# A change to a kernel

A Trainium2 kernel in raw Bass. Each change is traced through the code before it is run; then its result is given, and at the end why.

## The inputs

From the reference program:

~~~python
D_MODEL = 1024
BATCH = 1
SEQ = 256
DEPTH = 1
HEAD_DIM = 64
N_HEADS_MIX = D_MODEL // HEAD_DIM
N_FOX = N_HEADS_MIX // 2
N_MOBA = N_HEADS_MIX - N_FOX
FOX_W = N_FOX * HEAD_DIM
MOBA_W = N_MOBA * HEAD_DIM
IN_COLS = 3 * FOX_W + N_FOX + 3 * MOBA_W
FOX_Q_BLOCK = 128
MOBA_BLOCK = 256
MOBA_TOPK = 3
MOBA_Q_CHUNK = 16
N_BUCKETS = 32
MAX_DISTANCE = 128
N_MEM = 256
N_CROSS_HEADS = 4
CROSS_HEAD_DIM = D_MODEL // N_CROSS_HEADS
N_EXPERTS = 32
TOP_K = 4
D_EXPERT = D_MODEL
SWIGLU_LIMIT = 7.0
SWIGLU_ALPHA = 1.702
EXPERT_BLOCK = 128
DEEPNORM_ALPHA = (2 * DEPTH) ** 0.25
DEEPNORM_BETA = (8 * DEPTH) ** -0.25
LN_EPS = 1e-5
kernel_name = "fox_moba_hymba_deepnorm_moe"
_drawn_inputs = setup_inputs
def setup_inputs(seed: int = 0) -> dict:
    key = jax.random.key(seed)
    ks = jax.random.split(key, 24)
    D, L, F, E = D_MODEL, DEPTH, D_EXPERT, N_EXPERTS
    beta = DEEPNORM_BETA
    def nrm(k, shape, scale):
        return jax.random.normal(k, shape, jnp.float32) * scale
    col_scale = jnp.concatenate([
        jnp.ones((2 * FOX_W,), jnp.float32), jnp.full((FOX_W,), beta, jnp.float32),
        jnp.ones((N_FOX + 2 * MOBA_W,), jnp.float32), jnp.full((MOBA_W,), beta, jnp.float32)])
    return {
        "x": nrm(ks[0], (BATCH, SEQ, D), 1.0),
        "mem": nrm(ks[1], (BATCH, N_MEM, D), 1.0),
        "w_in": nrm(ks[2], (L, D, IN_COLS), D ** -0.5) * col_scale,
        "b_forget": 3.0 + nrm(ks[3], (L, N_FOX), 1.0),
        "w_mix_out": nrm(ks[4], (L, D, D), beta * D ** -0.5),
        "rel_bias": nrm(ks[5], (N_BUCKETS, N_MOBA), 0.5),
        "ln1_g": 1.0 + nrm(ks[6], (L, D), 0.02),
        "ln1_b": nrm(ks[7], (L, D), 0.02),
        "w_cq": nrm(ks[8], (L, D, D), D ** -0.5),
        "w_ck": nrm(ks[9], (L, D, D), D ** -0.5),
        "w_cv": nrm(ks[10], (L, D, D), beta * D ** -0.5),
        "w_co": nrm(ks[11], (L, D, D), beta * D ** -0.5),
        "ln2_g": 1.0 + nrm(ks[12], (L, D), 0.02),
        "ln2_b": nrm(ks[13], (L, D), 0.02),
        "w_router": nrm(ks[14], (L, D, E), D ** -0.5),
        "b_router": nrm(ks[15], (L, E), 0.01),
        "w_gate_up": nrm(ks[16], (L, E, D, 2 * F), beta * D ** -0.5),
        "b_gate_up": nrm(ks[17], (L, E, 2 * F), 0.01),
        "w_down": nrm(ks[18], (L, E, F, D), beta * F ** -0.5),
        "b_down": nrm(ks[19], (L, E, D), 0.01),
        "ln3_g": 1.0 + nrm(ks[20], (L, D), 0.02),
        "ln3_b": nrm(ks[21], (L, D), 0.02),
    }
def setup_inputs(seed=0):
    import zlib
    import numpy as np
    out = dict(_drawn_inputs(seed))
    spreads = {}
    factors = {'rel_bias': 2.713,
     'b_router': 20.811,
     'b_gate_up': 26.391,
     'b_down': 8.0,
     'ln3_g': 8.725,
     'ln3_b': 8.12}
    for name, (base, spread) in spreads.items():
        noise = np.random.default_rng([zlib.crc32(name.encode()), seed]).standard_normal(out[name].shape)
        drawn = base * np.exp(spread * noise) if base else spread * noise
        out[name] = __import__('jax').numpy.asarray(drawn.astype(out[name].dtype))
    for name, factor in factors.items():
        out[name] = (out[name] * factor).astype(out[name].dtype)
    return out
~~~

## The kernel

This version passes the check below. Parts that the changes do not touch are left out, as marked.

~~~python
import math
from contextlib import ExitStack
import numpy as np
import concourse.bass as bass
from concourse import mybir
P = 128
D = 1024
T = 256
TT = T // P
KD = D // P
HD = 64
NFOX = 8
NMOBA = 8
NH = NFOX + NMOBA
NPAIR = NH // 2
FW = NFOX * HD
NMEM = 256
NCH = 4
CHD = D // NCH
NE = 32
F = D
TOPK = 4
LIMIT = 7.0
SW_ALPHA = 1.702
ALPHA = 2.0 ** 0.25
EPS = 1e-5
NEG = -1e30
HALF = 512
CAP = 64
NBUCKETS, MAXDIST = 32, 128
XB = T // CAP - 1
NQ = NE * XB
MAXX = (T * TOPK) // CAP
NSTEP = NE + MAXX + 2
C_ID = 0
C_AID = C_ID + P
C_TRI = C_AID + P
C_ONE = C_TRI + P
C_STR = C_ONE + P
C_SEL = C_STR + P
C_MASK = C_SEL + P
# ... lines 42 to 44 left out
C_EID = C_IO32 + NE
C_BLK = C_EID + 1
C_EPS = C_BLK + 1
C_STK = C_EPS + 1
C_HM = C_STK + NE
NCONST = C_HM + P
BASE_PAIR = 6
GROUPS = ["qf", "kf", "vf", "qm", "km", "vm", "ck0", "ck1", "cv0", "wo0",
          "wo1", "cv1", "cq0", "cq1", "co0", "co1"]
GSLOTS = 6
CH = 6
GUC = 4
GUJ = KD // GUC
DNJ = KD // (CH - GUC)
SLOT = GUJ * 2 * F
ORDER = [4, 0, 1, 5, 6, 7, 8, 2, 3]
NSLOT = len(ORDER)
OPEN = 2 * NSLOT // CH
OPENING = ([(i, c) for i in range(2) for c in range(GUC)] + [(i, c) for i in range(2) for c in range(GUC, CH)]
           + [(e, c) for e in range(2, OPEN * 2) for c in range(CH)])
RINGED = OPEN * 2 * CH // NSLOT - OPEN * 2
FINAL = {(0, 0): 0, (0, 1): 1, (0, 2): 2, (0, 3): 3, (1, 0): 6, (1, 1): 7, (1, 2): 8, (1, 3): 4,
         (0, 4): 5, (0, 5): 0, (1, 4): 1, (1, 5): 2}
PIECES = [(4, 0, 2), (4, 2, 4), (5, 0, 2), (5, 2, 3), (5, 3, 4)]
def t5_bucket(n):
    exact = NBUCKETS // 2
    if n < exact:
        return n
    big = exact + int(np.float32(math.log(n / exact)) / np.float32(math.log(MAXDIST / exact)) * (NBUCKETS - exact))
    return min(big, NBUCKETS - 1)
# ... lines 75 to 100 left out
MIXER = [("a", 0), ("p", "qm", 0), ("a", 1), ("p", "km", 0), ("a", 2), ("p", "qm", 1), ("a", 3), ("p", "km", 1),
# ... lines 102 to 104 left out
CROSS = [("p", "cq0", 0), ("p", "cq0", 1), ("a", 0), ("p", "cq1", 0), ("a", 1), ("p", "cq1", 1), ("a", 2),
         ("a", 3), ("p", "cv1", 1), ("a", 4), ("a", 5)]
LAST_JOBS = [(4, ("co0", 0)), (5, ("co1", 0)), (6, ("co0", 1)), (7, ("rT", 0, 0)), (0, ("rT", 0, 1)),
# ... lines 108 to 141 left out
def hybrid_layer(nc, x, mem, w_in, b_forget, w_mix_out, rel_bias, ln1_g, ln1_b, w_cq, w_ck, w_cv, w_co,
# ... lines 143 to 145 left out
    ALU = mybir.AluOpType
    ACT = mybir.ActivationFunctionType
    AX = mybir.AxisListType.X
    JOB, USES = prefix_jobs()
    ctx = ExitStack()
    with ctx:
        ctx.enter_context(nc.allow_non_contiguous_dma("rows of weights, skewed and broadcast rows"))
        def sb(name, shape, dt=f32):
            return ctx.enter_context(nc.sbuf_tensor(name, shape, dt))
        def sem(name):
            return ctx.enter_context(nc.semaphore(name))
        ring = sb("ring", [P, CH, SLOT])
        K = sb("K", [P, NCONST])
# ... lines 159 to 168 left out
        L = sb("L", [P, 4, 512])
        PT = sb("PT", [P, 2, 512])
# ... lines 171 to 196 left out
        M = sb("M", [P, TT, NE])
# ... lines 198 to 200 left out
        E = sb("E", [P, TT, NE])
        gsum = sb("gsum", [P, TT, 2])
        RK = sb("RK", [P, TT, NSTEP])
        GT = sb("GT", [P, TT, NSTEP])
        SEL = sb("SEL", [P, NSTEP])
# ... lines 206 to 211 left out
        after = L[:, :, :].rearrange("p a b -> p (a b)")
# ... lines 213 to 215 left out
        S = after[:, 1024:1280].rearrange("p (t c) -> p t c", t=TT)
# ... lines 217 to 240 left out
        ysb = flat_v[:, 512:1536].rearrange("p (i n) -> p i n", i=2)
        rT = after[:, 0:1024].rearrange("p (k t) -> p k t", k=KD)
        gbuf = reg_k[:, 1024:1536]
        ubuf = reg_k[:, 1536:2048]
# ... lines 245 to 247 left out
        bank = [ctx.enter_context(nc.psum_tensor(f"bank{b}", [P, HALF], f32)) for b in range(8)]
        gate_ps, up_ps, xy_ps, tr_ps = bank[0], bank[1], bank[2], bank[3]
        acc = [[bank[4], bank[5]], [bank[6], bank[7]]]
        t5_dram = nc.dram_tensor("t5_rows", (NMOBA, 3 * P), f32).ap()
        c_dram = nc.dram_tensor("c_rows", (NFOX, T), f32).ap()
# ... lines 253 to 269 left out
        group_in = [sem(f"group_in{s}") for s in range(GSLOTS)]
        zeroed = sem("zeroed")
        dve_step = sem("dve_step")
        act_step = sem("act_step")
        fz_ready = sem("fz_ready")
        fl_ready = sem("fl_ready")
        logits_max = sem("logits_max")
        exp_done = sem("exp_done")
        rsum_ready = sem("rsum_ready")
        probs_ready = sem("probs_ready")
        c8_ready = sem("c8_ready")
        c_stored, c_in, decay_ready = sem("c_stored"), sem("c_in"), sem("decay_ready")
        xhat_act, nmr1_ready = sem("xhat_act"), sem("nmr1_ready")
        var_ready = sem("var_ready")
        std_ready = sem("std_ready")
        xhat_ready = sem("xhat_ready")
        gained = sem("gained")
        ln_out = sem("ln_out")
        gw_ready, gsum_ready = sem("gw_ready"), sem("gsum_ready")
        nmr_ready, xn_ready, gained2 = sem("nmr_ready"), sem("xn_ready"), sem("gained2")
        gained2_dve = sem("gained2_dve")
        x2_pool, x2_dve = sem("x2_pool"), sem("x2_dve")
        s_tile0_ready = sem("s_tile0_ready")
        ntop_ready = sem("ntop_ready")
        gexp_ready = sem("gexp_ready")
# ... lines 295 to 320 left out
        def wait_bank(eng, name):
            b, n = JOB[name]
            if n > 0:
                eng.wait_ge(evacuated[b], n)
        def wait_filled(eng, name):
            b, n = JOB[name]
            eng.wait_ge(filled[b], n + 1)
        def wait_evacuated(eng, name):
            b, n = JOB[name]
            eng.wait_ge(evacuated[b], n + 1)
        def B(name):
            return bank[JOB[name][0]]
        def fill(ins, name):
            ins.then_inc(filled[JOB[name][0]], 1)
        def evac(ins, name):
            ins.then_inc(evacuated[JOB[name][0]], 1)
        def group_tile(g):
            s = GROUPS.index(g) % GSLOTS
            return ring[:, s, :].rearrange("p (k n) -> p k n", n=HALF)
        def wait_group(eng, g):
            n = GROUPS.index(g)
            eng.wait_ge(group_in[n % GSLOTS], 16 * (n // GSLOTS + 1))
        FOX_BASE = {"qf": 0, "kf": FW, "vf": 2 * FW}
        MOBA_BASE = 3 * FW + NFOX
        MOBA = {"qm": MOBA_BASE, "km": MOBA_BASE + FW, "vm": MOBA_BASE + 2 * FW}
        def group_source(g):
            if g in FOX_BASE or g in MOBA:
                c = FOX_BASE[g] if g in FOX_BASE else MOBA[g]
                w = w_in[0][:, c:c + FW]
            else:
                w = {"ck": w_ck, "cv": w_cv, "wo": w_mix_out, "cq": w_cq, "co": w_co}[g[:2]][0]
                w = w[:, int(g[2]) * HALF:(int(g[2]) + 1) * HALF]
            return w.rearrange("(k p) n -> p k n", p=P)
        def chunk_source(e, c):
            if c < GUC:
                w = w_gate_up[0][bass.ds(e, 1), c * GUJ * P:(c + 1) * GUJ * P, :]
                return w.rearrange("o (p j) n -> p (o j) n", p=P)
            w = w_down[0][bass.ds(e, 1), (c - GUC) * DNJ * P:(c - GUC + 1) * DNJ * P, :]
            return w.rearrange("o (p j) n -> p (o j) n", p=P)
        def rows_of(flat, c):
            return flat.rearrange("p (j n) -> p j n", j=GUJ if c < GUC else DNJ)
        far = [reg_q[:, :], reg_bc[:, :, :, :].rearrange("p a k t -> p (a k t)"), reg_kv[:, :]]
        lent = reg_k[:, :].rearrange("p (j n) -> p j n", j=1)
        def slot_tile(n, c):
            s = ORDER[n % NSLOT]
            return rows_of(ring[:, s, :] if s < GSLOTS else far[s - GSLOTS], c)
# ... lines 367 to 397 left out
            def load_chunk(e, c, n):
                sp.dma_start(slot_tile(n, c), chunk_source(e, c)).then_inc(slot_in[n % NSLOT], 16)
            def load_half(n, j, arrived):
                e, c = OPENING[n]
                half = (GUJ if c < GUC else DNJ) // 2
                rows = slice(j * half, (j + 1) * half)
                sp.dma_start(slot_tile(n, c)[:, rows, :], chunk_source(e, c)[:, rows, :]).then_inc(arrived, 16)
            def wait_opening(n):
                e, c = OPENING[n]
                if e > 1:
                    wait_used(c, e + 1)
                elif c == GUC - 1:
                    sp.wait_ge(gu_done, e + 1)
                elif c == CH - 1:
                    sp.wait_ge(y_done, e + 1)
                else:
                    sp.wait_ge(chunks_used, e * (GUC - 1) + c + 1 if c < GUC else 2 * (GUC - 1) + e + 1)
            def wait_used(c, n):
                if c == GUC - 1:
                    sp.wait_ge(gu_done, n)
                elif c == CH - 1:
                    sp.wait_ge(y_done, n)
                else:
                    counted = c + 1 if c < GUC else c
                    sp.wait_ge(chunks_used, n * (CH - 2) + (counted - (CH - 2)))
# ... lines 423 to 485 left out
            def normalise(h, wid):
                pool.wait_ge(rsum_ready, h + 1)
                for tt, (a, b) in enumerate(wid):
                    last = nc.gpsimd.tensor_scalar(L[:, h % 4, a:b], L[:, h % 4, a:b],
                                                   rsums[:, h, tt:tt + 1], None, ALU.mult)
                last.then_inc(probs_ready, 1)
            def gain_and_bias(i, dst, tag):
                pool.wait_ge(ln_in[i], 32)
                for tt in range(TT):
                    wait_filled(pool, (tag, tt, 1))
                    nc.gpsimd.tensor_tensor(dst[:, tt, :], dst[:, tt, :], lng[i], ALU.mult).then_inc(gained, 1)
                    pool.wait_ge(gained, TT * i + tt + 1)
                    nc.gpsimd.tensor_tensor(dst[:, tt, :], dst[:, tt, :], lnb[i], ALU.add).then_inc(ln_out, 1)
# ... lines 499 to 532 left out
        def _(act):
            steps = [0]
            def chain(ins):
                steps[0] += 1
                ins.then_inc(act_step, 1)
                act.wait_ge(act_step, steps[0])
            def load_ln(i, g, b):
                act.dma_start(lng[i], g.to_broadcast([P, D])).then_inc(ln_in[i], 16)
                act.dma_start(lnb[i], b.to_broadcast([P, D])).then_inc(ln_in[i], 16)
            def copy(name, dst, src=None, scale=1.0):
                wait_filled(act, name)
                evac(nc.scalar.activation(dst, B(name)[:, :] if src is None else src, ACT.Copy, scale=scale), name)
            def two(name):
                return B(name)[:, :].rearrange("p (a t) -> p a t", a=2)
# ... lines 547 to 567 left out
            def evac_projection(g, j):
                if g == "qm":
                    copy((g, j), qT[:, 4 + 2 * j:6 + 2 * j, :], two((g, j)), HD ** -0.5)
                elif (g, j) == ("vm", 0):
                    copy((g, j), reg_v[:, 0, HALF:D])
                elif g[:2] == "cv":
                    c = int(g[2]) * HALF
                    copy((g, j), vc[:, j, c:c + HALF])
                elif g[:2] == "cq" and j == 0:
                    i = 4 * int(g[2])
                    copy((g, j), qcT[:, i:i + 2, :], B((g, j))[:, :].rearrange("p (a t) -> p a t", a=2), CHD ** -0.5)
            def exps(h, wid, src=None):
                act.wait_ge(logits_max, h + 1)
                for tt, (a, b) in enumerate(wid):
                    s = L[:, h % 4, a:b] if src is None else src[:, a:b]
                    last = nc.scalar.activation(L[:, h % 4, a:b], s, ACT.Exp, bias=negmax[:, h, tt:tt + 1],
                                                accum_out=psums[:, h, tt:tt + 1])
                return last
            for what, *n in MIXER:
# ... lines 587 to 593 left out
                if 0 <= s - 1 < NPAIR:
                    for h in (2 * (s - 1), 2 * (s - 1) + 1):
                        copy(("pt", h), probsT[h % 4], B(("pt", h))[:, 0:3 * P])
                if 0 <= s - 2 < NPAIR:
                    i = s - 2
                    copy(("o", i), oT[:, i, :], B(("o", i))[:, 0:T])
                if s < NPAIR:
                    for h in (2 * s, 2 * s + 1):
# ... lines 602 to 604 left out
            def std(i, tt):
                act.wait_ge(var_ready, TT * i + tt + 1)
                nc.scalar.activation(rstd[:, i, tt, 0:1], mv[:, i, tt, 1:2], ACT.Sqrt,
                                     bias=K[:, C_EPS:C_EPS + 1]).then_inc(std_ready, 1)
            def xT_copy(tag, i, tt):
                name = (tag, tt, 0)
                wait_filled(act, name)
                for k in range(4):
                    last = nc.scalar.activation(reg_b[:, k, tt * P:(tt + 1) * P], B(name)[:, k * P:(k + 1) * P],
                                                ACT.Identity, scale=lncol[:, i, k:k + 1], bias=lncol[:, i + 1, k:k + 1])
                evac(last, name)
# ... lines 616 to 625 left out
            for what, *n in CROSS:
# ... lines 627 to 632 left out
                if 0 <= s - 1 < NCH:
                    h = s - 1
                    if h >= 2:
                        wait_filled(act, ("co", h - 2))
                    copy(("cpt", h), PT[:, h % 2, :])
                if 0 <= s - 2 < NCH:
                    h = s - 2
                    copy(("co", h), ocT[:, 2 * h:2 * h + 2, :], B(("co", h))[:, :].rearrange("p (a t) -> p a t", a=2))
            act.wait_ge(ln_out, TT)
            load_ln(1, ln2_g, ln2_b)
# ... lines 643 to 645 left out
            def normalise(tt, half):
                cols = slice(half * HALF, (half + 1) * HALF)
                act.wait_ge(nmr_ready, tt + 1)
                nc.scalar.activation(x2[:, tt, cols], x1[:, tt, cols], ACT.Identity, scale=rstd[:, 1, tt, 1:2],
                                     bias=nmr[:, tt:tt + 1]).then_inc(xn_ready, 1)
            def four(name):
                return B(name)[:, :].rearrange("p (k t) -> p k t", k=4)
            std(1, 0)
            for half in range(2):
                normalise(0, half)
            copy(("rT", 0, 0), rT[:, 0:4, :], four(("rT", 0, 0)))
            copy(("rT", 1, 0), rT[:, 0:4, :], four(("rT", 1, 0)))
            std(1, 1)
            nc.scalar.activation(warm[:, 2:3], K[:, C_EPS:C_EPS + 1], ACT.Exp)
            act.wait_ge(ntop_ready, 1)
            for tt in range(TT):
                last = nc.scalar.activation(E[:, tt, :], lg[:, tt, :], ACT.Exp, bias=ntop[:, tt:tt + 1])
            last.then_inc(gexp_ready, 1)
            nc.scalar.activation(warm[:, 3:4], K[:, C_EPS:C_EPS + 1], ACT.Sigmoid)
            def evac_xgT(half, m):
                act.wait_ge((xgTa_done, xgTb_done)[half], m)
                nc.scalar.activation(xgT[:, 4 * half:4 * half + 4, :],
                                     (xy_ps, tr_ps)[half][:, :].rearrange("p (k c) -> p k c", k=4),
                                     ACT.Copy).then_inc((xgTa_sb, xgTb_sb)[half], 1)
            evac_xgT(0, 1)
            evac_xgT(1, 1)
            def pair(p, last=False):
                for i in range(2):
                    act.wait_ge(g_ready, p * 2 + (i + 1))
                    nc.scalar.activation(sig, gbuf, ACT.Sigmoid, scale=SW_ALPHA).then_inc(sig_ready, 1)
                    if i == 0:
                        act.wait_ge(sgT_done, p + 1)
                        nc.scalar.activation(SgT[:, :, :], xy_ps[:, :].rearrange("p (i t) -> p i t", i=2),
                                             ACT.Copy).then_inc(sgT_sb, 1)
                    elif not last:
                        evac_xgT(1, p + 2)
                        evac_xgT(0, p + 2)
                    act.wait_ge(hT_done, p * 2 + (i + 1))
                    nc.scalar.activation(hT_last if last and i == 1 else hT, tr_ps[:, :], ACT.Copy).then_inc(hT_sb, 1)
            act.wait_ge(x2_pool, 2)
            act.wait_ge(x2_dve, 2)
            load_ln(2, ln3_g, ln3_b)
            act.wait_ge(moe_zeroed, 1)
            act.dma_start(bdn[0:NE, :], b_down[0]).then_inc(bdn_in, 16)
            for i in range(2):
                act.wait_ge(g_ready, i + 1)
                nc.scalar.activation(sig, gbuf, ACT.Sigmoid, scale=SW_ALPHA).then_inc(sig_ready, 1)
                if i == 0:
                    act.wait_ge(sgT_done, 1)
                    nc.scalar.activation(SgT[:, :, :], xy_ps[:, :].rearrange("p (i t) -> p i t", i=2),
                                         ACT.Copy).then_inc(sgT_sb, 1)
                act.wait_ge(hT_done, i + 1)
                nc.scalar.activation(hT, tr_ps[:, :], ACT.Copy).then_inc(hT_sb, 1)
            evac_xgT(0, 2)
            evac_xgT(1, 2)
# ... lines 701 to 713 left out
            def normalise3(tt, half):
                std(2, tt)
                act.wait_ge(nmr3_ready, tt + 1)
                nc.scalar.activation(y3[:, 0, HALF:D] if tt == 0 else acc[tt][half][:, :], acc[tt][half][:, :], ACT.Identity,
                                     scale=rstd[:, 2, tt, 1:2], bias=nmr[:, tt:tt + 1]).then_inc(xhat3_ready, 1)
# ... lines 719 to 721 left out
        def _(dve):
            steps = [0]
            def chain(ins):
                steps[0] += 1
                ins.then_inc(dve_step, 1)
                dve.wait_ge(dve_step, steps[0])
            def copy(name, dst, src=None):
                wait_filled(dve, name)
                evac(nc.vector.tensor_copy(dst, B(name)[:, :] if src is None else src), name)
            def two(name):
                return B(name)[:, :].rearrange("p (a t) -> p a t", a=2)
# ... lines 733 to 759 left out
            def evac_projection(g, j):
                if g == "km":
                    copy((g, j), kT[:, 4 + 2 * j:6 + 2 * j, :], two((g, j)))
                elif (g, j) == ("vm", 1):
                    copy((g, j), reg_v[:, 1, HALF:D])
                elif g[:2] == "ck":
                    i = 4 * int(g[2]) + 2 * j
                    copy((g, j), kcT[:, i:i + 2, :], two((g, j)))
                elif g[:2] == "cq" and j == 1:
                    i = 4 * int(g[2]) + 2
                    wait_filled(dve, (g, j))
                    evac(nc.vector.tensor_scalar(qcT[:, i:i + 2, :], two((g, j)), CHD ** -0.5, None, ALU.mult), (g, j))
            def inverse_sums(h):
                dve.wait_ge(exp_done, h + 1)
                nc.vector.reciprocal(rsums[:, h, :], psums[:, h, :]).then_inc(rsum_ready, 1)
# ... lines 775 to 809 left out
            def residual_half(i, src, dst, name, tt, half):
                wait_filled(dve, name)
                cols = slice(half * HALF, (half + 1) * HALF)
                evac(nc.vector.scalar_tensor_tensor(out=dst[:, tt, cols], in0=src[:, tt, cols], scalar=ALPHA,
                                                    in1=B(name)[:, :], op0=ALU.mult, op1=ALU.add), name)
                wait_evacuated(dve, name)
                return nc.vector.bn_stats(stats[:, i, tt, half, :], dst[:, tt, cols])
            def variance(i, tt):
                nc.vector.bn_aggr(mv[:, i, tt, :], stats[:, i, tt, :, :].rearrange("p a b -> p (a b)")).then_inc(var_ready, 1)
            def inverse_std(i, tt):
                dve.wait_ge(var_ready, TT * i + tt + 1)
                dve.wait_ge(std_ready, TT * i + tt + 1)
                chain(nc.vector.reciprocal(rstd[:, i, tt, 1:2], rstd[:, i, tt, 0:1]))
# ... lines 823 to 870 left out
            dve.wait_ge(router_in, 32)
            name = ("gw", 0)
            wait_filled(dve, name)
            nc.vector.tensor_copy(gcol[:, :], B(name)[:, 0:NE])
            evac(nc.vector.tensor_tensor(brow[:, :], B(name)[:, NE:2 * NE], brow[:, :], ALU.add), name)
            wait_evacuated(dve, name)
            def scaled(tt):
                inverse_std(1, tt)
                chain(nc.vector.tensor_scalar(nmr[:, tt:tt + 1], mv[:, 1, tt, 0:1], rstd[:, 1, tt, 1:2], -1.0,
                                              ALU.mult, ALU.mult))
                nc.vector.scalar_tensor_tensor(out=lgb[:, tt, :], in0=gcol[:, :], scalar=nmr[:, tt:tt + 1], in1=brow[:, :],
                                               op0=ALU.mult, op1=ALU.add).then_inc(nmr_ready, 1)
            def rT_copy(tt):
                name = ("rT", tt, 1)
                copy(name, rT[:, 4:8, :], B(name)[:, :].rearrange("p (k t) -> p k t", k=4))
            def rpart_copy(tt):
                copy(("rpart", tt), rsb[:, tt, :], B(("rpart", tt))[:, 0:P])
            def logits(tt):
                name = ("router", tt)
                wait_filled(dve, name)
                dve.wait_ge(nmr_ready, tt + 1)
                evac(nc.vector.scalar_tensor_tensor(out=lg[:, tt, :], in0=B(name)[:, 0:NE], scalar=rstd[:, 1, tt, 1:2],
                                                    in1=lgb[:, tt, :], op0=ALU.mult, op1=ALU.add), name)
                wait_evacuated(dve, name)
                chain(nc.vector.max(top[:, tt, :], lg[:, tt, :]))
            def mask(tt):
                chain(nc.vector.max_index(topi[:, tt, :], top[:, tt, :], lg[:, tt, :]))
                chain(nc.vector.tensor_copy(topf[:, tt, :], topi[:, tt, :]))
                io32 = K[:, C_IO32:C_IO32 + NE]
                chain(nc.vector.tensor_tensor(eq4[:, tt, :, :],
                                              io32.rearrange("p (j e) -> p j e", j=1).to_broadcast([P, TOPK, NE]),
                                              topf[:, tt, 0:TOPK].rearrange("p (j e) -> p j e", e=1).to_broadcast([P, TOPK, NE]),
                                              ALU.is_equal))
                nc.vector.tensor_reduce(out=M[:, tt, :], in_=eq4[:, tt, :, :].rearrange("p j e -> p e j"), op=ALU.add,
                                        axis=AX).then_inc(mask_ready, 1)
            def ranks(tt):
                name = ("rank", tt)
                wait_filled(dve, name)
                dve.wait_ge(mask_ready, tt + 1)
                evac(nc.vector.tensor_tensor(RK[:, tt, 0:NE], B(name)[:, 0:NE], M[:, tt, :], ALU.mult), name)
                wait_evacuated(dve, name)
            dve.wait_ge(ln_out, TT)
            residual_half(1, x1, x1, ("co0", 0), 0, 0)
            chain(residual_half(1, x1, x1, ("co1", 0), 0, 1))
            variance(1, 0)
            scaled(0)
            residual_half(1, x1, x1, ("co0", 1), 1, 0)
            rT_copy(0)
            rpart_copy(0)
            logits(0)
            mask(0)
            io64 = K[:, C_IO64:C_IO64 + CAP]
            def places(dst, p, gates, tiles=range(TT)):
                for i in range(2):
                    for tt in tiles:
                        rk = RK[:, tt, bass.ds(p * 2 + i, 1)]
                        if gates:
                            last = nc.vector.tensor_scalar(
                                dst[:, tt, i * P:(i + 1) * P].rearrange("p (h c) -> p h c", h=2),
                                io64.rearrange("p (h c) -> p h c", h=1).to_broadcast([P, 2, CAP]), rk,
                                GT[:, tt, bass.ds(p * 2 + i, 1)], ALU.is_equal, ALU.mult)
                        else:
                            last = nc.vector.tensor_scalar(dst[:, tt, i * CAP:(i + 1) * CAP], io64, rk, None, ALU.is_equal)
                return last
            def select(i, step):
                nc.vector.tensor_scalar(bsel[:, i, :], K[:, C_HM:C_HM + P], SEL[:, bass.ds(step, 1)], None,
                                        ALU.mult).then_inc(bsel_ready, 1)
            ranks(0)
            places(S, 0, False, (0,)).then_inc(s_tile0_ready, 1)
            for i in range(2):
                select(i, i)
            chain(residual_half(1, x1, x1, ("co1", 1), 1, 1))
            variance(1, 1)
            rT_copy(1)
            scaled(1)
            rpart_copy(1)
            def gain2(half):
                cols = slice(half * HALF, (half + 1) * HALF)
                nc.vector.scalar_tensor_tensor(out=x2[:, 1, cols], in0=x1[:, 1, cols], scalar=mv[:, 1, 1, 0:1],
                                               in1=lng[1][:, cols], op0=ALU.subtract, op1=ALU.mult).then_inc(gained2_dve, 1)
            def scale_and_bias2(half):
                cols = slice(half * HALF, (half + 1) * HALF)
                dve.wait_ge(gained2_dve, half + 1)
                nc.vector.scalar_tensor_tensor(out=x2[:, 1, cols], in0=x2[:, 1, cols], scalar=rstd[:, 1, 1, 1:2],
                                               in1=lnb[1][:, cols], op0=ALU.mult, op1=ALU.add).then_inc(x2_dve, 1)
            dve.wait_ge(ln_in[1], 32)
            gain2(0)
            logits(1)
            nc.vector.tensor_scalar(ntop[:, :], top[:, :, 0], -1.0, None, ALU.mult).then_inc(ntop_ready, 1)
            mask(1)
            scale_and_bias2(0)
            ranks(1)
            places(S, 0, False, (1,)).then_inc(s_ready, 1)
            gain2(1)
            scale_and_bias2(1)
            dve.wait_ge(gexp_ready, 1)
            for tt in range(TT):
                last = nc.vector.scalar_tensor_tensor(out=E[:, tt, :], in0=E[:, tt, :], scalar=1.0, in1=M[:, tt, :],
                                                      op0=ALU.mult, op1=ALU.mult, accum_out=gsum[:, tt, 0:1])
            chain(last)
# ... lines 971 to 1015 left out
            swiglu(0, 0)
            places(S, 1, False).then_inc(s_ready, 1)
            swiglu(0, 1, acc[0])
            for i in range(2):
                dve.wait_ge(y_done, i + 1)
                nc.vector.tensor_copy(ysb[:, i, :], xy_ps[:, :]).then_inc(y_sb, 1)
                if i == 0:
                    places(Sg, 1, True).then_inc(sg_ready, 1)
            def pair(p, with_base=False):
                for i in range(2):
                    n1 = p * 2 + (i + 1)
                    swiglu(p, i)
                    if with_base and i == 0:
                        further_blocks()
                    if i == 0:
                        places(S, p + 1, False).then_inc(s_ready, 1)
                    else:
                        places(Sg, p + 1, True).then_inc(sg_ready, 1)
                    dve.wait_ge(y_done, n1)
                    nc.vector.tensor_copy(ysb[:, i, :], xy_ps[:, :]).then_inc(y_sb, 1)
# ... lines 1036 to 1041 left out
            for i in range(2):
                swiglu(p, i)
            places(S, p + 1, False).then_inc(s_ready, 1)
            places(Sg, p + 1, True).then_inc(sg_ready, 1)
            for i, ps in enumerate((xy_ps, tr_ps)):
# ... lines 1047 to 1054 left out
            def stats3(tt, half):
                return nc.vector.bn_stats(stats[:, 2, tt, half, :], acc[tt][half][:, :])
            def variance3(tt):
                nc.vector.bn_aggr(mv[:, 2, tt, :], stats[:, 2, tt, :, :].rearrange("p a b -> p (a b)")).then_inc(var_ready, 1)
            def scales3(tt):
                inverse_std(2, tt)
                nc.vector.tensor_scalar(nmr[:, tt:tt + 1], mv[:, 2, tt, 0:1], rstd[:, 2, tt, 1:2], -1.0,
                                        ALU.mult, ALU.mult).then_inc(nmr3_ready, 1)
            def gain3(tt, half):
                cols = slice(half * HALF, (half + 1) * HALF)
                nc.vector.scalar_tensor_tensor(out=acc[tt][half][:, :], in0=acc[tt][half][:, :], scalar=mv[:, 2, tt, 0:1],
                                               in1=lng[2][:, cols], op0=ALU.subtract, op1=ALU.mult).then_inc(gained3, 1)
            def scale_and_bias3(tt, half, n):
                cols = slice(half * HALF, (half + 1) * HALF)
                dve.wait_ge(gained3, n)
                nc.vector.scalar_tensor_tensor(out=y3[:, tt, cols], in0=acc[tt][half][:, :], scalar=rstd[:, 2, tt, 1:2],
                                               in1=lnb[2][:, cols], op0=ALU.mult, op1=ALU.add).then_inc(biased, 1)
# ... lines 1072 to 1079 left out
            variance3(1)
            dve.wait_ge(var_ready, TT * 2 + 2)
            dve.wait_ge(ln_in[2], 32)
            gain3(0, 0)
# ... lines 1084 to 1091 left out
        def _(pe):
            mm = nc.tensor.matmul
            def transposes(src, tag, j):
                name = (tag, j)
                wait_bank(pe, name)
                for tt in range(TT):
                    for a in range(2):
                        k = 2 * j + a
                        last = nc.tensor.transpose(B(name)[:, a * T + tt * P:a * T + (tt + 1) * P],
                                                   src[:, tt, k * P:(k + 1) * P], ident)
                fill(last, name)
# ... lines 1103 to 1142 left out
            def x_arrived(k):
                if k % 2 == 0:
                    wait_evacuated(pe, ("xT", k // 2))
                if k in (0, 2):
                    pe.wait_ge(first_in[k // 2], 16)
                elif k == 4:
                    wait_group(pe, "qf")
# ... lines 1150 to 1191 left out
            def heads_arrived(k):
                if k == 0 or k == NH // 2 - 1:
                    for i in range(NH // 2 - 1) if k == 0 else (k,):
                        wait_evacuated(pe, ("o", i))
# ... lines 1196 to 1265 left out
            def normed_arrived(tag):
                def arrived(k):
                    if k % 4 == 0:
                        for tt in range(TT):
                            wait_evacuated(pe, (tag, tt, k // 4))
                return arrived
# ... lines 1272 to 1313 left out
            def cross_arrived(k):
                if k % 2 == 0:
                    wait_evacuated(pe, ("co", k // 2))
            name = ("gw", 0)
            wait_bank(pe, name)
            pe.wait_ge(gsum_ready, 1)
            fill(mm(B(name)[:, 0:2 * NE], one, gsum2[:, :, :].rearrange("p s e -> p (s e)"), start=True, stop=True), name)
            def transpose_residual(tt, half):
                name = ("rT", tt, half)
                wait_bank(pe, name)
                wait_evacuated(pe, ("co" + str(half), tt))
                for j in range(4):
                    k = 4 * half + j
                    last = nc.tensor.transpose(B(name)[:, j * P:(j + 1) * P], x1[:, tt, k * P:(k + 1) * P], ident)
                fill(last, name)
            def router_part(tt, half):
                name = ("rpart", tt)
                if half == 0:
                    wait_bank(pe, name)
                wait_evacuated(pe, ("rT", tt, half))
                for j in range(4):
                    k = 4 * half + j
                    last = mm(B(name)[j * NE:(j + 1) * NE, 0:P], gbw[:, 0, k, :], rT[:, k, :],
                              start=(half == 0), stop=(half == 1), skip_group_check=True)
                if half == 1:
                    fill(last, name)
            def router(tt):
                name = ("router", tt)
                wait_bank(pe, name)
                wait_evacuated(pe, ("rpart", tt))
                fill(mm(B(name)[:, 0:NE], rsb[:, tt, :], K[:, C_STK:C_STK + NE], start=True, stop=True), name)
            def rank(tt):
                name = ("rank", tt)
                wait_bank(pe, name)
                if tt == 1:
                    mm(B(name)[:, 0:NE], one, M[:, 0, :], start=True, stop=False)
                pe.wait_ge(mask_ready, tt + 1)
                fill(mm(B(name)[:, 0:NE], tri, M[:, tt, :], start=(tt == 0), stop=True), name)
            def gather(half, tiles=range(TT)):
                for tt in tiles:
                    for j in range(4):
                        k = 4 * half + j
                        d = (k // GUJ) * GUJ * P + k % GUJ
                        last = mm((xy_ps, tr_ps)[half][:, j * P:(j + 1) * P], x2[:, tt, d:d + GUJ * (P - 1) + 1:GUJ],
                                  S[:, tt, :], start=(tt == 0 and j == 0), stop=(tt == TT - 1), skip_group_check=True)
                if TT - 1 in tiles:
                    last.then_inc((xgTa_done, xgTb_done)[half], 1)
            tokens_out("co0", 0, ocT, cross_arrived)
# ... lines 1362 to 1365 left out
            tokens_out("co1", 1, ocT, between={
                1: [lambda: router_part(0, 0), lambda: router_part(0, 1), lambda: transpose_residual(1, 0)],
                3: [lambda: router(0)],
                5: [lambda: router_part(1, 0)],
                6: [lambda: rank(0)]})
            transpose_residual(1, 1)
            wait_evacuated(pe, ("router", 0))
            wait_evacuated(pe, ("rank", 0))
            pe.wait_ge(s_tile0_ready, 1)
            pe.wait_ge(x2_pool, 2)
            gather(0, (0,))
            router_part(1, 1)
            router(1)
            gather(1, (0,))
            def base(p):
                pe.wait_ge(rep_ready, 1)
# ... lines 1382 to 1386 left out
                for tt in range(TT):
                    for half in range(2):
                        mm(acc[tt][half][:, :], K[:, C_AID:C_AID + P], x2[:, tt, half * HALF:(half + 1) * HALF],
                           start=False, stop=False, skip_group_check=True)
                pe.wait_ge(cand_ready, 1)
                mm(xy_ps[0:NQ, 0:1], K[0:NQ, C_STR:C_STR + NQ], cand[:, 1:2], start=True, stop=True).then_inc(pos_done, 1)
                pe.wait_ge(bdn_in, 16)
                pe.wait_ge(tab_sb, 1)
                for tt in range(TT):
                    for half in range(2):
                        mm(acc[tt][half][:, :], repT[:, 1, tt * P:(tt + 1) * P], bdn[0:NQ, half * HALF:(half + 1) * HALF],
                           start=False, stop=False, skip_group_check=True)
                pe.wait_ge(pq_ready, 1)
                for j in range(2):
# ... lines 1401 to 1405 left out
                mm(xy_ps[0:1, 6 * MAXX:6 * MAXX + 1], K[0:NQ, C_ONE:C_ONE + 1], cand[:, 1:2],
                   start=True, stop=True).then_inc(over_done, 1)
            def scatter(i, opens=False, tiles=range(TT)):
                for tt in tiles:
                    for half in range(2):
                        rows = slice(half * CAP, (half + 1) * CAP)
                        last = mm(acc[tt][half][:, :], SgT[rows, i, tt * P:(tt + 1) * P], ysb[rows, i, :],
                                  start=opens, stop=False, skip_group_check=True)
                    yield last
            def scattered(i, opens=False, tiles=range(TT)):
                for _ in scatter(i, opens, tiles):
                    pass
            def biases(n, i, banks=(gate_ps, up_ps)):
                if not (type(n) is int and n < 2):
                    pe.wait_ge(gu_read, n)
                pe.wait_ge(bsel_ready, n + 1)
                for g, ps in enumerate(banks):
                    rows = slice(g * 2 * NE, (g + 1) * 2 * NE)
                    mm(ps[:, :], bsel[rows, i, :], bgu[rows, :], start=True, stop=False, skip_group_check=True)
            def chunk(p, i, c, stage):
# ... lines 1426 to 1442 left out
                return slot_tile(n, c)
            def gate_up(p, i, stage, banks=(gate_ps, up_ps), behind={}):
                if i == 0:
                    pe.wait_ge(xgTa_sb, p + 1)
                opening = stage == "open" and type(p) is int and p == 0
                for n, k in enumerate([1, 0] + list(range(2, KD)) if opening and i == 0 else range(KD)):
                    if i == 0 and k == KD // 2:
                        pe.wait_ge(xgTb_sb, p + 1)
                    c, j = k // GUJ, k % GUJ
                    if n % GUJ == 0:
                        w = chunk(p, i, c, stage)
                    if opening and (i, k) == (0, 0):
                        pe.wait_ge(lent_in, 16)
                        w = lent
                    for ps, c0 in zip(banks, (0, F)):
                        for half in range(2):
                            col = c0 + half * HALF
                            last = mm(ps[half * CAP:(half + 1) * CAP, :], xgT[:, k, i * CAP:(i + 1) * CAP],
                                      w[:, j, col:col + HALF], start=False, stop=(k == KD - 1), skip_group_check=True)
                    if opening and (i, n) in ((0, 0), (0, 2)):
                        last.then_inc(opened, 1)
                    elif n % GUJ == GUJ - 1 and k < KD - 1:
                        last.then_inc(chunks_used, 1)
                        if c in behind:
                            behind[c]()
                last.then_inc(gu_done, 1)
            def transpose_h(n1):
                pe.wait_ge(h_ready, n1)
                for j in range(4):
                    last = nc.tensor.transpose(tr_ps[:, j * P:(j + 1) * P], ubuf[:, j:j + DNJ * (P - 1) + 1:DNJ], ident)
                last.then_inc(hT_done, 1)
# ... lines 1474 to 1482 left out
                    if j == DNJ - 1 and k < KD - 1:
                        last.then_inc(chunks_used, 1)
                if k == KD - 1:
                    last.then_inc(y_done, 1)
            def first_pair():
                def scatter_columns():
                    pe.wait_ge(sg_ready, 1)
                    for i in range(2):
                        for tt in range(TT):
                            done = nc.tensor.transpose(xy_ps[:, i * T + tt * P:i * T + (tt + 1) * P],
                                                       Sg[:, tt, i * P:(i + 1) * P], ident)
                    done.then_inc(sgT_done, 1)
                gate_up(0, 0, "open")
                biases(1, 1, acc[0])
                gate_up(0, 1, "open", acc[0], {0: scatter_columns, 1: lambda: transpose_h(1)})
                pe.wait_ge(sgT_sb, 1)
                pe.wait_ge(hT_sb, 1)
                down(0, 0, "open")
                transpose_h(2)
                pe.wait_ge(y_sb, 1)
                scattered(0, True)
                pe.wait_ge(s_ready, 2)
                gather(0)
                biases(2, 0)
                pe.wait_ge(hT_sb, 2)
                gather(1)
                pe.wait_ge(xgTa_sb, 2)
                down(0, 1, "open")
            def final_down(p, i, ps, h, between):
                for k in range(KD):
# ... lines 1513 to 1528 left out
            def final_pair(p):
                gate_up(p, 0, "final")
                pe.wait_ge(y_sb, p * 2)
                scattered(1)
# ... lines 1533 to 1540 left out
                biases(p * 2 + 1, 1)
                gate_up(p, 1, "final")
                pe.wait_ge(sgT_sb, p + 1)
                pe.wait_ge(hT_sb, p * 2 + 1)
                final_down(p, 0, xy_ps, hT, lambda: transpose_h(p * 2 + 2))
                def first_scatter():
                    pe.wait_ge(y_sb, p * 2 + 1)
                    scattered(0, tiles=(0,))
# ... lines 1549 to 1552 left out
                for done in scatter(1):
                    done.then_inc(tile_done, 1)
            def pair(p, stage, with_base=False):
                gate_up(p, 0, stage)
                if stage != "further":
                    pe.wait_ge(y_sb, p * 2)
# ... lines 1559 to 1573 left out
                down(p, 0, stage)
                gate_up(p, 1, stage)
                pe.wait_ge(s_ready, p + 2)
                gather(1)
                pe.wait_ge(y_sb, p * 2 + 1)
                scattered(0)
                gather(0)
                pe.wait_ge(xgTb_sb, p + 2)
                transpose_h(p * 2 + 2)
                biases(p * 2 + 2, 0)
                pe.wait_ge(xgTa_sb, p + 2)
                pe.wait_ge(hT_sb, p * 2 + 2)
                down(p, 1, stage)
                if stage == "further":
                    pe.wait_ge(y_sb, p * 2 + 2)
                    for done in scatter(1):
                        pass
                    done.then_inc(further_done, 1)
            wait_evacuated(pe, ("rT", 0, 1))
            wait_evacuated(pe, ("rpart", 0))
            pe.wait_ge(bgu_in, 64)
            biases(0, 0)
            rank(1)
            pe.wait_ge(s_ready, 1)
            pe.wait_ge(x2_dve, 1)
            gather(0, (1,))
            pe.wait_ge(x2_dve, 2)
            gather(1, (1,))
            for b in range(8):
                pe.wait_ge(evacuated[b], USES[b])
            first_pair()
            for p in range(1, OPEN):
                pair(p, "open")
            with pe.Fori(OPEN, BASE_PAIR) as p:
                pair(p, "loop")
            pair(BASE_PAIR, "loop", with_base=True)
            with pe.Fori(BASE_PAIR + 1, NE // 2 - 1) as p:
                pair(p, "loop")
            final_pair(NE // 2 - 1)
            pe.wait_ge(tables_ready, 1)
            extra = pe.value_load(ctl[0:1, MAXX:MAXX + 1], min_val=0, max_val=MAXX // 2)
            with pe.If(extra > 0):
                pe.wait_ge(s_ready, NE // 2 + 1)
                gather(1)
                gather(0)
                biases(NE, 0)
                with pe.Fori(NE // 2, extra + NE // 2) as p:
                    pair(p, "further")
INS = ["x", "mem", "w_in", "b_forget", "w_mix_out", "rel_bias", "ln1_g", "ln1_b", "w_cq", "w_ck", "w_cv", "w_co",
       "ln2_g", "ln2_b", "w_router", "b_router", "w_gate_up", "b_gate_up", "w_down", "b_down", "ln3_g", "ln3_b"]
def kernel(**inputs):
    import concourse.bacc as bacc
    from concourse.bass_utils import run_bass_kernel_spmd
    nc = bacc.Bacc("TRN2", target_bir_lowering=False, num_devices=1)
    arrays = {f"in_{n}": np.ascontiguousarray(inputs[n]) for n in INS}
    arrays["in_consts"] = constants()
    args = [nc.dram_tensor(n, a.shape, mybir.dt.from_np(a.dtype), kind="ExternalInput").ap() for n, a in arrays.items()]
    out = nc.dram_tensor("out", (1, T, D), mybir.dt.float32, kind="ExternalOutput").ap()
    hybrid_layer(nc, *args, out)
    r = run_bass_kernel_spmd(nc, [arrays], core_ids=[0])
    return r.results[0]["out"]
~~~

## The check

Each version is built for the chip and then run in the instruction-level simulator with its race detector on. The run must end, and the outputs must be finite and agree with the reference within bounds. A version can fail by a data race, a semaphore race, a deadlock, NaN or inf, wrong values, a read of memory that it has not written, or a refusal by the build. The simulator fills memory that was never written with NaN and refuses most reads of bytes that still belong to an earlier tile. The race detector takes semaphore waits and drains, with what follows from them, as order. Queue order serves between TensorE's matmuls and transposes, except in the row-tile case below; on another engine it does not order a compute instruction's write after an earlier compute instruction's read, whatever the distance. It also counts as data races, when nothing orders them, two engines on one PSUM bank and 32-partition quadrant, reads included; two matmuls from different row tiles of one tiling mode into one bank and quadrant; and two Pool instructions in which different Q7 cores both read or both write the same 16 partitions, the cores being counted from each operand's start partition. A wait on an engine's compute instruction covers its earlier compute instructions. Most reads of SBUF or PSUM bytes last written under another tensor's name are refused, padding included.

## Change 1, to the kernel above

~~~diff
--- before.py
+++ after.py
@@ -279,6 +279,7 @@
         probs_ready = sem("probs_ready")
         c8_ready = sem("c8_ready")
         c_stored, c_in, decay_ready = sem("c_stored"), sem("c_in"), sem("decay_ready")
+        rT_act = sem("rT_act")
         xhat_act, nmr1_ready = sem("xhat_act"), sem("nmr1_ready")
         var_ready = sem("var_ready")
         std_ready = sem("std_ready")
@@ -655,6 +656,8 @@
                 normalise(0, half)
             copy(("rT", 0, 0), rT[:, 0:4, :], four(("rT", 0, 0)))
             copy(("rT", 1, 0), rT[:, 0:4, :], four(("rT", 1, 0)))
+            wait_filled(act, ("rT", 1, 1))
+            nc.scalar.activation(rT[:, 6:8, :], four(("rT", 1, 1))[:, 2:4, :], ACT.Copy).then_inc(rT_act, 1)
             std(1, 1)
             nc.scalar.activation(warm[:, 2:3], K[:, C_EPS:C_EPS + 1], ACT.Exp)
             act.wait_ge(ntop_ready, 1)
@@ -941,9 +944,10 @@
                 select(i, i)
             chain(residual_half(1, x1, x1, ("co1", 1), 1, 1))
             variance(1, 1)
-            rT_copy(1)
+            name = ("rT", 1, 1)
+            copy(name, rT[:, 4:6, :], B(name)[:, :].rearrange("p (k t) -> p k t", k=4)[:, 0:2, :])
+            rpart_copy(1)
             scaled(1)
-            rpart_copy(1)
             def gain2(half):
                 cols = slice(half * HALF, (half + 1) * HALF)
                 nc.vector.scalar_tensor_tensor(out=x2[:, 1, cols], in0=x1[:, 1, cols], scalar=mv[:, 1, 1, 0:1],
@@ -1331,6 +1335,8 @@
                 if half == 0:
                     wait_bank(pe, name)
                 wait_evacuated(pe, ("rT", tt, half))
+                if (tt, half) == (1, 1):
+                    pe.wait_ge(rT_act, 1)
                 for j in range(4):
                     k = 4 * half + j
                     last = mm(B(name)[j * NE:(j + 1) * NE, 0:P], gbw[:, 0, k, :], rT[:, k, :],
@@ -1342,11 +1348,13 @@
                 wait_bank(pe, name)
                 wait_evacuated(pe, ("rpart", tt))
                 fill(mm(B(name)[:, 0:NE], rsb[:, tt, :], K[:, C_STK:C_STK + NE], start=True, stop=True), name)
+            def rank_of_first_tile():
+                wait_bank(pe, ("rank", 1))
+                mm(B(("rank", 1))[:, 0:NE], one, M[:, 0, :], start=True, stop=False)
             def rank(tt):
                 name = ("rank", tt)
-                wait_bank(pe, name)
-                if tt == 1:
-                    mm(B(name)[:, 0:NE], one, M[:, 0, :], start=True, stop=False)
+                if tt == 0:
+                    wait_bank(pe, name)
                 pe.wait_ge(mask_ready, tt + 1)
                 fill(mm(B(name)[:, 0:NE], tri, M[:, tt, :], start=(tt == 0), stop=True), name)
             def gather(half, tiles=range(TT)):
@@ -1492,7 +1500,10 @@
                             done = nc.tensor.transpose(xy_ps[:, i * T + tt * P:i * T + (tt + 1) * P],
                                                        Sg[:, tt, i * P:(i + 1) * P], ident)
                     done.then_inc(sgT_done, 1)
-                gate_up(0, 0, "open")
+                def second_half():
+                    pe.wait_ge(x2_dve, 2)
+                    gather(1, (1,))
+                gate_up(0, 0, "open", behind={0: second_half})
                 biases(1, 1, acc[0])
                 gate_up(0, 1, "open", acc[0], {0: scatter_columns, 1: lambda: transpose_h(1)})
                 pe.wait_ge(sgT_sb, 1)
@@ -1591,14 +1602,13 @@
                     done.then_inc(further_done, 1)
             wait_evacuated(pe, ("rT", 0, 1))
             wait_evacuated(pe, ("rpart", 0))
+            rank_of_first_tile()
             pe.wait_ge(bgu_in, 64)
             biases(0, 0)
             rank(1)
             pe.wait_ge(s_ready, 1)
             pe.wait_ge(x2_dve, 1)
             gather(0, (1,))
-            pe.wait_ge(x2_dve, 2)
-            gather(1, (1,))
             for b in range(8):
                 pe.wait_ge(evacuated[b], USES[b])
             first_pair()
~~~

### Trace

1. Hunks in diff order.
 - `rT_act` is a new semaphore.
 - ACT, after the `("rT", 1, 0)` copy, waits on `filled` for `("rT", 1, 1)`, copies `four(...)[:, 2:4, :]` to `rT[:, 6:8, :]` and increments `rT_act`.
 - DVE copies only `rT[:, 4:6, :]` of that job instead of `rT_copy(1)`, and `rpart_copy(1)` moves ahead of `scaled(1)`.
 - PE `router_part(1, 1)` also waits for `rT_act >= 1`.
 - PE splits the `one` by `M[:, 0, :]` matmul off `rank(1)` into `rank_of_first_tile`.
 - `first_pair` passes `behind={0: second_half}`, which runs `gather(1, (1,))`.
 - PE calls `rank_of_first_tile()` before the `bgu_in` wait, and the old `x2_dve >= 2` wait and `gather(1, (1,))` before `first_pair` go.

2. Semaphore `rT_act`: one increment on an ACT instruction, one wait at 1. No other printed line uses it, and no second increment can satisfy the wait.

3. Bytes of the split copy. The view has k = 4 blocks of 128 columns. DVE takes columns 0..255 of the bank into `rT` k = 4, 5. ACT takes columns 256..511 into k = 6, 7. Together they cover what `rT_copy(1)` wrote, and the SBUF halves are disjoint. Both engines may read PSUM and write SBUF, so the operands are legal.

4. Does the ACT write of `rT[:, 6:8, :]` overtake PE's read of tile 0's values? `router_part(0, 1)` is issued inside `tokens_out("co1", ...)`, before `transpose_residual(1, 1)`. The ACT wait on `filled` for `("rT", 1, 1)` is raised by the last of those transposes, and a wait on a PE instruction covers PE's earlier ones. The earlier DVE write of k = 6, 7 is ordered too: `router_part(0, 1)` waited for `("rT", 0, 1)` to be evacuated. Both WAR and WAW are closed.

5. Does anything order the two PSUM reads of `("rT", 1, 1)`? `JOB[name]` gives one bank for that job, so ACT's columns 256..511 and DVE's columns 0..255 lie in the same 2 KiB bank and in all four quadrants. The two reads are:
 - ACT: `wait_filled(act, ("rT", 1, 1))`, then `nc.scalar.activation(rT[:, 6:8, :], ...)`.
 - DVE: `copy(name, rT[:, 4:6, :], ...)`, whose `wait_filled(dve, name)` is the same condition, `filled[b] >= n + 1`.
 One PE increment releases both.

6. Search for an ACT-before-DVE path. DVE's instructions before the copy are `residual_half(... ("co1", 1) ...)`, its `chain` wait and `variance(1, 1)`; none waits on an ACT instruction that follows the new activation. DVE waits for `std_ready` only in `scaled(1)`, which now follows both copies. `rpart_copy(1)` waits on PE, hence on `rT_act`, but it comes after the DVE read. The PE transpose waits for `co1` tile 1, which DVE evacuates, and that does not involve the new ACT read. There is no path.

7. Search for a DVE-before-ACT path. Before the new activation ACT waits on `std_ready` producers' `var_ready` for tile 0, `nmr_ready` 1, and `filled` for `("rT", 0, 0)`, `("rT", 1, 0)` and `("rT", 1, 1)`. None follows the DVE copy of `("rT", 1, 1)`. The `var_ready` wait in `std(1, 1)` comes after the activation, and `variance(1, 1)` precedes the copy anyway. The DVE copy's `evac` increment is not waited for by ACT. The two reads are unordered.

8. The Trainium skill's PSUM page says two engines on one bank and quadrant collide, reads against reads included, even with disjoint columns; ScalarE read with VectorE read was measured to raise the error. The stated check counts that as a data race. Different columns therefore do not excuse it, and any run reaches these two instructions.

9. Can the run stop before that point? DVE's moved `rpart_copy(1)` needs PE `router_part(1, 1)`, which needs `rT_act`. ACT reaches it after `normalise(0, ...)`, needing only `nmr_ready` 1 from `scaled(0)`. PE's preceding waits are `s_tile0_ready` and `x2_pool >= 2`; the first is raised earlier in DVE's order, and the Pool lines behind the second are left out, but they were waited for at the same PE place before. No printed cycle runs through `scaled(1)`: ACT's `std(1, 1)` needs `variance(1, 1)`, issued before `rpart_copy(1)`.

10. Reuse of the bank after DVE alone raises `evacuated`: a later PE job there could start while ACT still reads. PE waits for `rT_act` in `router_part(1, 1)`. When half is 1 that wait precedes its matmuls, and every later PE job follows it. The printed lines put only `gather(0, (0,))` between `transpose_residual(1, 1)` and that wait; it writes `xy_ps`, bank 2. Whether bank 2 holds this job rests on left-out `LAST_JOBS` lines, so no fault is claimed.

11. `rank_of_first_tile` reads `M[:, 0, :]`; PE already waited `mask_ready >= 1` in `rank(0)`. `biases(0, 0)` now falls between its two matmuls, starting groups in banks 0 and 1. Previously `rank(1)` came after those biases, with its own `start=True`; had it shared bank 0 or 1, it would have destroyed bias rows that `gate_up` accumulates on. The passing values exclude that sharing, so the `first_mm` of biases does not clear the rank group's bits.

12. `second_half`: in `gate_up(0, 0, "open")` the order is k = 1, 0, 2, ... At n = 0 the branch is `opened`; at n = 1, k = 0, c = 0, `chunks_used` is raised and `behind[0]()` runs. It waits `x2_dve >= 2`, adds tile 1 into `tr_ps` and raises `xgTb_done`. At k = 4 PE waits `xgTb_sb >= 1`, after the gather was issued, so ACT's `evac_xgT(1, 1)` can run. `S` is rewritten by `places(S, 1, False)` only after `swiglu(0, 0)`, whose body is left out but which consumes the finished gate and up sums. `gate_up` writes banks 0 and 1, leaving `tr_ps` open undisturbed. No fault shows here.

13. Weighing: steps 5 to 8 give a collision with no ordering in either direction, met on the straight-line path before the experts start. The remaining hunks hold up on the printed lines. The forecast is a data race on the PSUM bank of `("rT", 1, 1)` between ACT's and DVE's reads.

Verdict before the run: it fails with a data race (chance of passing: 3 in 100).

### Result

The version failed with a data race.

~~~text
PsumBankConflict: PSUM bank conflict (core 0): DVE READ(bank6) and the earlier Activation READ(bank6) both use PSUM bank 6, partitions 0-31, and nothing orders them: the earlier instruction is Activation instruction #123 and engine DVE is only synchronized with Activation instructions through #122.
Prior Instruction I-656 : ACT Activation wait:S[filled6]>=14 out=[dt.float32@L_set+768:[[2048, 128], [1, 256]]] in=[dt.float32@bank6_set+256:[[512, 128], [1, 256]], 0, 1, 0] func=ActivationFunctionType.Copy  update:S[rT_act]++1
Current Instruction I-1121 : DVE TensorCopy wait:S[filled6]>=14 out=[dt.float32@L_set+512:[[2048, 128], [1, 256]]] in=[dt.float32@bank6_set:[[512, 128], [1, 256]]]  update:S[evacuated6]++1
~~~

## Trying a fix

Steps 5 to 8 found this: I-656 (ACT, columns from 256) and I-1121 (DVE, columns from 0) read `bank6` on the same `filled6` >= 14. A repair that keeps both reads must order them; making DVE wait for `rT_act` also puts `evacuated6` after both reads.

~~~diff
--- before.py
+++ after.py
@@ -946,4 +946,5 @@
             variance(1, 1)
             name = ("rT", 1, 1)
+            dve.wait_ge(rT_act, 1)
             copy(name, rT[:, 4:6, :], B(name)[:, :].rearrange("p (k t) -> p k t", k=4)[:, 0:2, :])
             rpart_copy(1)
~~~

The increment of `rT_act` comes with ACT's finished read, so DVE's read follows it. The new risk is a cycle: ACT needs `nmr_ready` 1 and the filled jobs, and the PE transposes need `("co1", 1)` evacuated, all supplied before DVE's wait. One increment serves both waits at 1. The later `gather(1, (1,))` could still meet a left-out load that reuses memory, but the printed lines show no such conflict. Chance of passing: 86 in 100.

The patched version passed the check.

The pass bears out the cause: the patch cures the conflict with the order needed, though nothing was run on a chip. The split copy stays; the overlap of the two reads goes. `pe.wait_ge(rT_act, 1)` is now redundant, since `evacuated` follows both reads. The forecast's "all supplied before DVE's wait" is too strong: PE's fill may arrive during that wait. PE's way to that fill runs through the left-out body of `tokens_out`, so that no cycle closes rests on the run having ended. No run tested `second_half` or the early rank matmul alone.

## Why change 1 failed

The deciding rule is the check's, which the Trainium skill's PSUM page shares: two engines on one bank and quadrant conflict, reads included. Before the change `rT_copy(1)` gave DVE the whole bank, so no second reader existed.

A chip would be harmed whenever the reads overlap: that page measured such read pairs raising `PSUM_COLLISION`, and the colliding readers mostly got wrong data. How often they would overlap here was not measured.

The trace in hindsight. The forecast was right, and steps 5 to 8 decided it. Step 6 is false in "DVE waits for `std_ready` only in `scaled(1)`": `scaled(0)` also calls `inverse_std`, waiting `std_ready` for TT * 1 + 0 + 1 = 3. `std(1, 0)` raises that before the new activation, so the conclusion stands.

Step 10's doubt is settled: the job sits in bank 6, not bank 2, where `gather(0, (0,))` writes. Step 9's list of PE's waits is incomplete: PE also waits there for the evacuations of `("router", 0)` and `("rank", 0)`, which DVE raises earlier in `logits(0)` and `ranks(0)`, so no cycle follows. Its "needing only `nmr_ready` 1" holds for `normalise(0, ...)` alone: before the new activation ACT also waits for `var_ready` and the `filled` counts that step 7 lists. Step 9 leaned on left-out Pool lines, step 12 on the left-out `swiglu` body. The patched version keeps the early rank matmul and `second_half` of steps 11 and 12 as the change made them, so its pass agrees with those steps under the check.

To carry over. When two engines access one PSUM bank and 32-partition quadrant, as in an evacuation split between ACT and DVE, look for waits or drains that order the two accesses, reads included; disjoint columns and a shared fill semaphore give no order.
